# A change to a kernel

A Trainium2 kernel in raw Bass for eight cores. Each change is traced through the code before it is run; then its result is given, and at the end why.

## The inputs

From the reference program:

~~~python
D_MODEL = 1024
BATCH = 1
SEQ = 1024
DEPTH = 1
GRID_W = 64
CTX_LEN = 256
N_MLA_HEADS = 8
MLA_Q_RANK = 256
MLA_KV_RANK = 128
MLA_NOPE_DIM = 64
MLA_ROPE_DIM = 32
MLA_QK_DIM = MLA_NOPE_DIM + MLA_ROPE_DIM
MLA_V_DIM = 64
N_GLA_HEADS = 4
GLA_DK = 64
GLA_DV = 128
GLA_GATE_RANK = 16
GLA_GATE_NORM = 16.0
GLA_CHUNK = 64
D_FF = 2816
MACARON_WEIGHT = 0.5
Q_BLOCK = 128
ROPE_BASE = 10000.0
EPS = 1e-6
N_MOD = 9
D_MLA_OUT = N_MLA_HEADS * MLA_V_DIM
D_GLA_OUT = N_GLA_HEADS * GLA_DV
D_MIX = D_MLA_OUT + D_GLA_OUT
IN_SPLITS = (MLA_Q_RANK, MLA_KV_RANK + MLA_ROPE_DIM, N_GLA_HEADS * GLA_DK, N_GLA_HEADS * GLA_DK,
             D_GLA_OUT, D_GLA_OUT, 2 * GLA_GATE_RANK)
D_IN = 256 + 160 + 256 + 256 + 512 + 512 + 32
kernel_name = "hybrid_mla_gla_macaron_dit_block"
_drawn_inputs = setup_inputs
def setup_inputs(seed: int = 0) -> dict:
    key = jax.random.key(seed)
    ks = jax.random.split(key, 24)
    f32 = jnp.float32
    nrm = lambda k, shape, s: jax.random.normal(k, shape, f32) * s
    L, D = DEPTH, D_MODEL
    return {
        "x": nrm(ks[0], (BATCH, SEQ, D), 1.0),
        "c": nrm(ks[1], (BATCH, D), 1.0),
        "ctx": nrm(ks[2], (BATCH, CTX_LEN, D), 1.0),
        "c_ctx": nrm(ks[3], (D,), 1.0),
        "w_ada": nrm(ks[4], (L, D, N_MOD * D), 0.5 * D ** -0.5),
        "b_ada": nrm(ks[5], (L, N_MOD * D), 0.02),
        "norm_pre": 1.0 + nrm(ks[6], (L, 3, D), 0.05),
        "norm_post": 1.0 + nrm(ks[7], (L, 3, D), 0.05),
        "ffn1_w_in": nrm(ks[8], (L, D, 2 * D_FF), D ** -0.5),
        "ffn1_w_out": nrm(ks[9], (L, D_FF, D), D_FF ** -0.5),
        "ffn2_w_in": nrm(ks[10], (L, D, 2 * D_FF), D ** -0.5),
        "ffn2_w_out": nrm(ks[11], (L, D_FF, D), D_FF ** -0.5),
        "w_in": nrm(ks[12], (L, D, D_IN), D ** -0.5),
        "mla_q_norm": 1.0 + nrm(ks[13], (L, MLA_Q_RANK), 0.05),
        "mla_w_qb": nrm(ks[14], (L, MLA_Q_RANK, N_MLA_HEADS * MLA_QK_DIM), MLA_Q_RANK ** -0.5),
        "mla_kv_norm": 1.0 + nrm(ks[15], (L, MLA_KV_RANK), 0.05),
        "mla_w_kvb": nrm(ks[16], (L, MLA_KV_RANK, N_MLA_HEADS * (MLA_NOPE_DIM + MLA_V_DIM)), MLA_KV_RANK ** -0.5),
        "gla_w_a_fwd": nrm(ks[17], (L, GLA_GATE_RANK, N_GLA_HEADS * GLA_DK), GLA_GATE_RANK ** -0.5),
        "gla_b_a_fwd": nrm(ks[18], (L, N_GLA_HEADS * GLA_DK), 0.1),
        "gla_w_a_bwd": nrm(ks[19], (L, GLA_GATE_RANK, N_GLA_HEADS * GLA_DK), GLA_GATE_RANK ** -0.5),
        "gla_b_a_bwd": nrm(ks[20], (L, N_GLA_HEADS * GLA_DK), 0.1),
        "gla_norm": 1.0 + nrm(ks[21], (L, GLA_DV), 0.05),
        "w_out": nrm(ks[22], (L, D_MIX, D), D_MIX ** -0.5),
    }
def setup_inputs(seed=0):
    import zlib
    import numpy as np
    out = dict(_drawn_inputs(seed))
    spreads = {}
    factors = {'norm_post': 2.913,
     'mla_q_norm': 8.0,
     'mla_kv_norm': 8.0,
     'gla_b_a_fwd': 6.474,
     'gla_b_a_bwd': 6.363,
     'gla_norm': 20.797}
    for name, (base, spread) in spreads.items():
        noise = np.random.default_rng([zlib.crc32(name.encode()), seed]).standard_normal(out[name].shape)
        drawn = base * np.exp(spread * noise) if base else spread * noise
        out[name] = __import__('jax').numpy.asarray(drawn.astype(out[name].dtype))
    for name, factor in factors.items():
        out[name] = (out[name] * factor).astype(out[name].dtype)
    return out
~~~

## The kernel

This version passes the check below. Parts that the changes do not touch are left out, as marked.

~~~python
from contextlib import ExitStack
import numpy as np
import concourse.bass as bass
from concourse import mybir
CORES = 8
P = 128
D = 1024
DK = D // P
LAT = 1024
CTX = 256
TOK = LAT + CTX
FF = 2816
FJ = FF // P
HEADS, NOPE, ROPE, VD = 8, 64, 32, 64
# ... lines 15 to 18 left out
GRID_W = 64
EPS = 1e-6
GATE_NORM = 16.0
BANK = 512
# ... lines 23 to 35 left out
GROUPS = FF // 256
# ... lines 37 to 40 left out
def flat(ap):
    return ap.rearrange("p a b -> p (a b)")
def build(nc, x_t, cond, cond_cols, w_shift, w_ada, b_ada, pre, post, f1_in, f1_out, f2_in, f2_out, w_ks, w_tm, w_ow,
          rope_wa, consts_d, mask_d, gnorm_d, w_qb, w_kvb, w_out, out):
    with ExitStack() as ctx:
        def sem(name):
            return ctx.enter_context(nc.semaphore(name))
# ... lines 48 to 50 left out
        def put(name, shape, dt, at=None):
            size = int(np.prod(shape[1:])) * (1 if dt == U8 else 4)
            at = plan["at"] if at is None else at
            t = nc.alloc_sbuf_tensor_at(name, list(shape), dt, offset=at)
            plan["at"] = at + -(-size // 32) * 32
            assert plan["at"] <= end, (name, plan["at"] - end)
            return t
        bank = ctx.enter_context(nc.psum_tensor("bank", [P, 8, BANK], F32))
# ... lines 59 to 68 left out
        ident, tri = const_sb[:, 0:P], const_sb[:, P:3 * P].rearrange("p (a b) -> p a b", b=P)
# ... lines 70 to 78 left out
        def kb(n):
            return arena + n * 1024
# ... lines 81 to 121 left out
        h_tok = put("h_tok", [P, D], F32, at=kb(0))
# ... lines 123 to 187 left out
        wkv_hi = put("wkv_hi", [P, 2 * BANK], F32R, at=kb(153))
        wkv_lo = put("wkv_lo", [P, 2 * BANK], F32R)
# ... lines 190 to 193 left out
        wo_raw = put("wo_raw", [P, DK, D], F32, at=kb(40))
        wo_hi = put("wo_hi", [P, 3, D], F32R, at=kb(120))
        wo_lo = put("wo_lo", [P, 3, D], F32R)
        m_hi = put("m_hi", [P, DK, P], F32R, at=kb(27))
        m_lo = put("m_lo", [P, DK, P], F32R)
        rows = put("rows", [P, 3, D], F32, at=kb(177))
# ... lines 200 to 212 stand in the diff
        assert plan["at"] == kb(199)
        link_sem = {n: sem(f"{n}_link") for n in ("dve", "act", "pool")}
        count = {n: 0 for n in link_sem}
        def link(eng, name, ins):
            count[name] += 1
            ins.then_inc(link_sem[name], 1)
            eng.wait_ge(link_sem[name], count[name])
        EXP_LN = "natural_log_exp_and_others"
        consts_in = sem("consts_in")
        CONSTS = 16 * 4
        filled = sem("filled")
        CONST_FILLS = 3
        ada_in = [sem(f"ada_in{i}") for i in range(4)]
        ada_c_in, ada_c_cond_in, ada_c_silu, ada_c_mul, ada_c_sum = (
            sem(f"ada_c_{n}") for n in ("in", "cond_in", "silu", "mul", "sum"))
        cond_in, cond_silu, ada_mul, gains_done = (sem(n) for n in ("cond_in", "cond_silu", "ada_mul", "gains_done"))
        PARTS = (ada_a, ada_b)
        shift_mm, shift_out = sem("shift_mm"), sem("shift_out")
# ... lines 231 to 251 left out
        def shift_scalar(act):
            act.wait_ge(shift_mm, DK)
            act.activation(shift_rows[:, :], flat(bank[0:2, 4:6]), ACT.Copy).then_inc(shift_out, 1)
        def shift_vector(dve):
            dve.wait_ge(shift_mm, DK + 1)
            dve.tensor_tensor(mods[:, 0], bank[:, 3, 0:2 * DK].rearrange("p (k c) -> p k c", c=2), bada_sb[:, 0],
                              ALU.add).then_inc(gains_done, 1)
# ... lines 259 to 265 left out
        def ada_tile(dve, a, t):
# ... lines 267 to 273 left out
            for c in range(a.conds):
# ... lines 275 to 277 left out
                dve.tensor_tensor_reduce(out=a.junk[:, n % 2], in0=a.w[:, t % 4], in1=cond_all[c][:, :], scale=1.0,
                                         scalar=0.0, op0=ALU.mult, op1=ALU.add,
                                         accum_out=mods[:, m, k, c:c + 1]).then_inc(ada_mul, 1)
# ... lines 281 to 323 left out
        def ada_b_pool_mul(pool, n):
# ... lines 325 to 332 left out
            pool.tensor_tensor(ada_b_pool[:, n % 2], ada_b.w[:, 3], cond_all[c][:, :], ALU.mult).then_inc(ada_c_mul, 1)
# ... lines 334 to 342 left out
        def ada_c_pool(pool, n):
# ... lines 344 to 347 left out
            pool.tensor_tensor(ada_c_w[:, :], ada_c_w[:, :], ada_c_cond[:, :], ALU.mult).then_inc(ada_c_mul, 1)
# ... lines 349 to 354 left out
        class Norms:
            def __init__(self, n, room, steps, post_s, pre_s):
                self.room, self.steps, self.post_s, self.pre_s = room, steps, post_s, pre_s
                self.x_in = [sem(f"{n}_x_in{c}") for c in range(len(CHUNKS))]
                if self.posts():
                    self.added = (sem(f"{n}_added_even"), sem(f"{n}_added_odd"))
                self.hi, self.lo, self.squared, self.stat, self.rooted, self.scaled = (
                    sem(f"{n}_{x}") for x in ("hi", "lo", "squared", "stat", "rooted", "scaled"))
# ... lines 363 to 368 left out
        def norm_sum(pe, q, n, k):
# ... lines 370 to 373 left out
            pe.matmul(bank[:, norm_bank(q, n), 0:w], ones[:, :], norm_sq(q, n, k)[:, 0:w], start=(k == 0),
                      stop=(k == DK - 1)).then_inc(q.stat, 1)
# ... lines 376 to 378 left out
        def norm_square(act, q, n, k):
            kind, c = q.steps[n]
# ... lines 381 to 386 left out
            if n * DK + k >= 4 and not (q is n2 and n == 0):
                act.wait_ge(q.stat, n * DK + k - 3)
            act.activation(norm_sq(q, n, k)[:, 0:CHUNKS[c][1]], res[c][:, k], ACT.Square).then_inc(q.squared, 1)
        def norm_root(act, q, n):
            w = CHUNKS[q.steps[n][1]][1]
            act.wait_ge(q.stat, (n + 1) * DK)
# ... lines 393 to 404 left out
        def norm_scale(dve, q, n, k):
            kind, c = q.steps[n]
# ... lines 407 to 414 left out
            dve.scalar_tensor_tensor(out=y if kind == "post" else q.room.tmp[:, k % 2, 0:w], in0=y,
                                     scalar=gain[:, k, which:which + 1], in1=q.room.rstd[:, n % 2, 0:w],
                                     op0=ALU.mult, op1=ALU.mult).then_inc(q.scaled, 1)
        def norm_low(dve, q, n, k):
# ... lines 419 to 421 left out
            dve.scalar_tensor_tensor(out=a_lo[c][:, k], in0=q.room.tmp[:, k % 2, 0:w],
                                     scalar=mods[:, 3 * q.pre_s, k, which:which + 1],
                                     in1=a_hi[c][:, k].bitcast(F32), op0=ALU.add,
                                     op1=ALU.subtract).then_inc(q.lo, 1)
# ... lines 426 to 430 left out
        def pre_vector(dve, q, n, before=lambda k: None):
# ... lines 432 to 438 left out
        def post_vector(dve, q, n, before=lambda k: None):
# ... lines 440 to 473 left out
        def w1_low(dve, j, half, part=None):
# ... lines 475 to 477 left out
            ins = dve.tensor_tensor(w1_lo[:, half, x], w1_raw[:, half, x], w1_hi[:, half, x].bitcast(F32), ALU.subtract)
# ... lines 479 to 563 left out
        def ffn_scalar(act):
# ... lines 565 to 593 left out
            def last_hidden(c):
# ... lines 595 to 599 left out
                act.activation(u_f[:, x], bank[:, c, 0:w], ACT.Silu).then_inc(f_silu, 1)
# ... lines 601 to 608 left out
        def ffn_vector(dve, more):
# ... lines 610 to 613 left out
            def gated(j, half=None):
# ... lines 615 to 618 left out
                ins = dve.tensor_tensor(u_f[:, x], u_f[:, x], gate_value(1)[:, x], ALU.mult)
                if half != 0:
                    ins.then_inc(f_u, 1)
            def u_low(j, half=None):
# ... lines 623 to 625 left out
                ins = dve.tensor_tensor(u_lo[:, u_slot(j), x], u_f[:, x], u_hi[:, u_slot(j), x].bitcast(F32),
# ... lines 627 to 629 left out
            def last_gated(c):
# ... lines 631 to 634 left out
                dve.tensor_tensor(u_f[:, x], u_f[:, x], bank[:, 3 + c, 0:w], ALU.mult).then_inc(f_u, 1)
            def last_low(c):
# ... lines 637 to 639 left out
                dve.tensor_tensor(u_lo[:, u_slot(FJ - 1), x], u_f[:, x], u_hi[:, u_slot(FJ - 1), x].bitcast(F32),
                                  ALU.subtract).then_inc(f_u_lo, 1)
            def add(g, n):
# ... lines 643 to 647 left out
                else:
                    if n == 0:
                        dve.wait_ge(f_y_add, g * Y_STEPS)
                    ins = dve.tensor_tensor(y, y, acc, ALU.add)
# ... lines 652 to 689 left out
            for n in range(1, DK):
                add(PAIRS - 1, n)
# ... lines 692 to 694 left out
            post_vector(dve, n2, 0, before=lambda k: add(PAIRS - 1, DK + k))
            def add_last_chunk(k):
                for n in range(2 * k, min(2 * k + 2, DK)):
                    add(PAIRS - 1, 2 * DK + n)
            pre_vector(dve, n2, 1, before=add_last_chunk)
            for n in range(2, N2_STEPS):
                (post_vector if n2.steps[n][0] == "post" else pre_vector)(dve, n2, n)
        CTX_TILE = LAT // P
        def chunk_of(t):
# ... lines 704 to 709 stand in the diff
            [("gT", 0), ("zo", 0), ("tm", 0), ("kT", 0), ("ld", 0), ("ld", 1), ("tm", 1), ("lv", 0), ("ld", 2), ("G", 0),
             ("tm", 2), ("lv", 1), ("ld", 3), ("tm", 3), ("lv", 2), ("ld", 4)] +
            [("z", 1), ("z", 2), ("lv", 3), ("ld", 5), ("z", 3), ("R", 0), ("tm", 4)] + many("E", 1, 2, 3) +
            [("lv", 4), ("ld", 6), ("tm", 5), ("S", 0), ("z", 4), ("z", 5), ("lv", 5), ("ld", 7), ("tm", 6), ("z", 6),
             ("z", 7), ("lv", 6), ("R", 1), ("lv", 7), ("qd", 0), ("tm", 7)] + many("E", 4, 5, 6, 7) +
            [("kvs", 0), ("kvs", 1), ("tm", 8), ("T", 0), ("S", 1), ("z", 8), ("z", 9), ("kvs", 2), ("qT", 0), ("R", 2),
             ("wq", 0), ("wkv", 0), ("kvn", 0), ("tm", 9), ("rot", 0), ("K", 0), ("q", 0)] + many("E", 8, 9) +
            many("V", 0, 1) + [("s", 0)] + many("V", 2, 3) + [("max", 0), ("exp", 0), ("S", 2)] + many("V", 4, 5) +
# ... lines 718 to 732 stand in the diff
            elif kind == "tm":
                turn(("gv", i), 2 * (i % 2))
                turn(("gk", i), 2 * (i % 2) + 1)
            elif kind == "lv":
                turn(("lv", i, 0), 4)
                turn(("lv", i, 1), 5)
            elif kind in ("z", "E", "S", "T", "kvs", "V", "qT", "pv", "o"):
                turn((kind, i), 6 + six % 2)
                six += 1
            elif kind == "row":
                turn((kind, i, 0), 6)
                turn((kind, i, 1), 7)
        wide, wide_turns = 0, {}
        for kind, i in STEPS:
# ... lines 747 to 749 left out
        bank_full = [sem(f"bank_full{b}") for b in range(8)]
        bank_free = [sem(f"bank_free{b}") for b in range(8)]
        wide_full = [sem(f"wide_full{b}") for b in range(2)]
        wide_free = [sem(f"wide_free{b}") for b in range(2)]
# ... lines 754 to 758 left out
        def full(eng, name):
            b, n = turns[name]
            eng.wait_ge(bank_full[b], n + 1)
            return bank[:, b]
# ... lines 763 to 777 left out
        def wide_done(eng, name):
            g, n = wide_turns[name]
            eng.wait_ge(wide_full[g], n + 1)
            return flat(bank[:, 3 * g:3 * g + 3])
# ... lines 782 to 788 left out
        raw_in = [sem(f"raw_in{i}") for i in range(RAW)]
        TM_IN = 5
        tm_in = [sem(f"tm_in{i}") for i in range(TM_IN)]
        wq_in, wkv_in, mask_in, rope_in, gnorm_in = (sem(f"{n}_in") for n in ("wq", "wkv", "mask", "rope", "gnorm"))
        ow_hi_s, raw_hi, raw_lo, ow_mm, tm_hi_s, tm_lo_s, ga_out, own_ones, own_out, qa_scaled, gate_out = (
            sem(n) for n in ("ow_hi", "raw_hi", "raw_lo", "ow_mm", "tm_hi_s", "tm_lo_s", "ga_out", "own_ones", "own_out",
                             "qa_scaled", "gate_out"))
        zo_sp, zo_cum, lv_dif, lv_exp, lv_mul, diag_mul, qd_exp, qd_mul, z_sp, gla_r, kd_out, o_root = (
            sem(n) for n in ("zo_sp", "zo_cum", "lv_dif", "lv_exp", "lv_mul", "diag_mul", "qd_exp", "qd_mul", "z_sp", "gla_later",
                             "kd_out", "o_root"))
        kv_squared, kvn_out, kvn_hi_s, kvn_lo_s, wq_hi_s, wq_lo_s, wkv_hi_s, wkv_lo_s, qn_hi_s, qn_lo_s = (
            sem(n) for n in ("kv_squared", "kvn_out", "kvn_hi_s", "kvn_lo_s", "wq_hi_s", "wq_lo_s", "wkv_hi_s",
                             "wkv_lo_s", "qn_hi_s", "qn_lo_s"))
        q_raw, q_hi_s, q_lo_s, rot_hi, rot_lo, v_hi_s, k_hi_s, k_lo_s, s_max, p_hi_s, m_hi_s, m_lo_s = (
# ... lines 803 to 811 stand in the diff
        FFN1_DONE = PAIRS * Y_STEPS
# ... lines 813 to 820 stand in the diff
        wa = rope[0:2 * GRANK + 1, 0:2 * GATES]
        STAT = {"qa": 0, "decay": 8, "o": 16, "max": 24, "bias": 32, "sum": 40, "y": 48, "h": 49, "y2": 50}
        def stat(name, n=0, width=1):
            return stats[:, STAT[name] + n:STAT[name] + n + width]
        def split_of(l):
            if l < KS_LOADS:
# ... lines 827 to 861 left out
        def second_sync(sp):
# ... lines 863 to 884 left out
            sp.dma_start(gnorm_row[:, :], gnorm_d.partition_broadcast(P)).then_inc(gnorm_in, 16)
            full(sp, ("side", 2))
            sp.dma_start(mask_raw[:, :, :], mask_d).then_inc(mask_in, 16)
            sp.dma_start(wq_raw[:, :, :], w_qb).then_inc(wq_in, 16)
            full(sp, ("gk", 7))
            sp.dma_start(wkv_raw[:, :], w_kvb).then_inc(wkv_in, 16)
# ... lines 891 to 900 stand in the diff
            def g2_load(g):
# ... lines 902 to 916 stand in the diff
            def h(i):
                acc = claim(pe, ("h", i))
                pe.wait_ge(n2.rooted, 2)
                for k in range(4):
                    last = pe.transpose(acc[:, k * P:(k + 1) * P], res[0][:, 4 * i + k, 0:P], ident)
                last.then_inc(b_full(("h", i)), 1)
            def kv_or_side(name, c, m):
# ... lines 924 to 927 left out
                x = slice(m * P, (m + 1) * P)
# ... lines 929 to 1063 left out
            def K(pr):
# ... lines 1065 to 1071 left out
                last.then_inc(w_full(("K", pr)), 1)
# ... lines 1073 to 1091 left out
            def pv(h):
# ... lines 1093 to 1102 left out
                last.then_inc(b_full(("pv", h)), 1)
            def row(i):
                pe.wait_ge(gains_done, 4)
                col = (gain_post[:, 1], gain_pre[:, 2], mods[:, 6], gain_post[:, 2])[i]
                for half in range(2):
                    acc = claim(pe, ("row", i, half))
                    for k in range(4):
                        last = pe.matmul(acc[:, k * P:(k + 1) * P],
                                         col[:, 4 * half + k, 0:1].to_broadcast([P, P]), ident, start=True, stop=True)
                    last.then_inc(b_full(("row", i, half)), 1)
            def turned(acc, src):
                for k in range(DK):
                    last = pe.transpose(acc[:, k * P:(k + 1) * P], src[:, k * P:(k + 1) * P], ident)
                return last
            def mT(_):
# ... lines 1118 to 1120 left out
                turned(acc, mix).then_inc(w_full(("mT", 0)), 1)
# ... lines 1122 to 1130 left out
            for kind, i in PROJ + STEPS:
                if (kind, i) == ("side", 0):
                    norm_step(pe, n2, 4)
                if (kind, i) == ("kv", 1):
                    norm_step(pe, n2, 5)
                do.get(kind, skip)(i)
            assert wide % 2 == 0
            pe.wait_ge(wide_free[0], wide // 2)
            y = flat(bank[:, 0:2])
            for k in range(DK):
                pe.wait_ge(wo_lo_s, k + 1)
                pe.wait_ge(m_lo_s, 1)
                for c in range(2):
                    x = slice(c * BANK, (c + 1) * BANK)
# ... lines 1145 to 1162 stand in the diff
            def turn2(g):
                pe.wait_ge(u2_s, g + 1)
                acc = bank[:, 2 + g % 2]
                if g >= 2:
                    pe.wait_ge(u2_lo_s, g - 1)
                for i in range(2):
                    last = pe.transpose(acc[:, i * P:(i + 1) * P], u2[:, g % 2, i * P:(i + 1) * P], ident)
# ... lines 1170 to 1177 stand in the diff
                                      (g2_hi[:, g % 2, i, x], g2_lo[g % G_SLOTS][:, i, x]), g == 0 and i == 0,
                                      g == GROUPS - 1 and i == 1)
                last.then_inc(y2_mm, 1)
            for b in (6, 7):
                pe.wait_ge(bank_free[b], had[b])
            for g in range(GROUPS):
# ... lines 1184 to 1188 left out
            turn2(GROUPS - 1)
            project2(GROUPS - 2)
            project2(GROUPS - 1)
        def second_scalar(act):
            def copy(dst, src):
                return act.activation(dst, src, ACT.Copy)
# ... lines 1195 to 1201 left out
            def h(i):
# ... lines 1203 to 1206 left out
                copy(h_tok[:, i * BANK:(i + 1) * BANK], src).then_inc(b_free(("h", i)), 1)
            def kv(c):
                t0, w, _ = CHUNKS[c]
                src = full(act, ("kv", c))
                copy(kvx[:, t0:t0 + w], src[:, 0:w]).then_inc(b_free(("kv", c)), 1)
            def side_(c):
                t0, w, _ = CHUNKS[c]
                src = full(act, ("side", c))
                copy(side[0:2 * GRANK, t0:t0 + w], src[0:2 * GRANK, 0:w]).then_inc(ga_out, 1)
            def oa(_):
                src = full(act, ("oa", 0))
                copy(own[:, 0:BANK], src).then_inc(own_out, 1)
# ... lines 1219 to 1225 left out
            def ts(k):
# ... lines 1227 to 1229 left out
                copy(tm_hi[:, k], tm_raw[:, k]).then_inc(tm_hi_s, 1)
            def gT(_):
                src = full(act, ("gT", 0))
                copy(flat(gq[:, :, :]), src[:, 0:2 * P]).then_inc(b_free(("gT", 0)), 1)
            def kT(_):
                src = full(act, ("kT", 0))
                copy(flat(gk[:, :, :]), src[:, 0:2 * P]).then_inc(b_free(("kT", 0)), 1)
            def zo_(_):
                src = full(act, ("zo", 0))
                softplus(flat(zo[:, :, :]), src).then_inc(zo_sp, 1)
            def tm(t):
# ... lines 1241 to 1245 left out
                copy(kv_tok(t)[:, GATES:], src).then_inc(b_free(("gv", t)), 1)
                src = full(act, ("gk", t))
                copy(kv_tok(t)[:, 0:GATES], src[:, 0:GATES]).then_inc(b_free(("gk", t)), 1)
# ... lines 1249 to 1253 left out
            def qd(_):
                act.wait_ge(zo_cum, 2)
                act.activation(flat(zo[:, :, :]), flat(cum[:, :, :]), ACT.Exp, scale=1 / GATE_NORM).then_inc(qd_exp, 1)
# ... lines 1257 to 1272 left out
            def kvs(c):
                t0, w, _ = CHUNKS[c]
                if c == 0:
# ... lines 1276 to 1278 left out
                    act.activation(kv_sq[:, :], kvx[:, :], ACT.Square).then_inc(kv_squared, 1)
# ... lines 1280 to 1283 left out
            def wq(_):
                act.wait_ge(wq_in, 16)
                full(act, ("gk", 7))
                copy(wq_hi[:, :, :], wq_raw[:, :, :]).then_inc(wq_hi_s, 1)
            def wkv(_):
# ... lines 1289 to 1292 left out
                copy(wkv_hi[:, :], wkv_raw[:, :]).then_inc(wkv_hi_s, 1)
            def qT(_):
                freed(act, ("qT", 0))
                copy(qn_hi[:, :, :], qn[:, :, :]).then_inc(qn_hi_s, 1)
            def kvn(_):
                act.wait_ge(kvn_out, 1)
                copy(kvn_hi[:, :], kvx[:, :]).then_inc(kvn_hi_s, 1)
            def q(_):
                src = wide_done(act, ("q", 0))[:, 0:HEADS * P]
                copy(flat(q_f[0:NOPE]), src[0:NOPE]).then_inc(q_raw, 1)
                wide_freed(act, ("q", 0))
                copy(q_hi[0:QK], q_f[0:QK]).then_inc(q_hi_s, 1)
            def rot(_):
                for c in range(NCH):
                    freed(act, ("side", c))
                for slot in range(2):
                    copy(k_hi[NOPE:QK, slot], side[NOPE:QK, :]).then_inc(rot_hi, 1)
            def V(t):
                src = full(act, ("V", t))
                copy(v_hi[:, t], src).then_inc(v_hi_s, 1)
            def K(pr):
# ... lines 1314 to 1317 left out
                for hh in range(2):
                    copy(k_hi[0:NOPE, hh], src[hh * NOPE:(hh + 1) * NOPE, 0:TOK]).then_inc(k_hi_s, 1)
            def exp(h):
# ... lines 1321 to 1324 left out
                act.activation(probs[:, h % 2], src, ACT.Exp, scale=SCALE, bias=stat("bias", h),
                               accum_out=stat("sum", h)).then_inc(w_free(("s", h)), 1)
            def t_(h):
# ... lines 1328 to 1330 left out
                copy(p_hi[h % 2][:, :], src).then_inc(p_hi_s, 1)
# ... lines 1332 to 1340 left out
            def row(i):
                if i == 0:
                    freed(act, ("o", 0))
                for half in range(2):
                    src = full(act, ("row", i, half))
                    dst = rows[:, i] if i < 3 else row_last[:, :]
                    copy(dst[:, half * BANK:(half + 1) * BANK], src).then_inc(b_free(("row", i, half)), 1)
            def mT(_):
                src = wide_done(act, ("mT", 0))[:, 0:D]
                copy(flat(m_hi[:, :, :]), src).then_inc(m_hi_s, 1)
            def wo(k):
# ... lines 1352 to 1354 left out
                if k >= 3:
                    act.wait_ge(wo_mm, k - 2)
                copy(wo_hi[:, k % 3], wo_raw[:, k]).then_inc(wo_hi_s, 1)
# ... lines 1358 to 1362 left out
            def own_high(r):
# ... lines 1364 to 1367 left out
                copy(hi, src).then_inc(ow_hi_s, 1)
# ... lines 1369 to 1412 left out
            for kind, i in STEPS:
                do.get(kind, skip)(i)
            for k in range(2, DK):
                wo(k)
            def g1_high(g):
                loaded(act, g1_in, g)
                if g == 1:
# ... lines 1420 to 1426 stand in the diff
                    act.wait_ge(wo_mm, DK)
                if g >= 2:
                    act.wait_ge(y2_mm, g - 1)
                copy(g2_hi[:, g % 2], g2_raw[g % G_SLOTS][:, :, :]).then_inc(g2_hi_s, 1)
# ... lines 1431 to 1448 stand in the diff
                    act.wait_ge(u2_s, g - 1)
                act.activation(gate2[:, g % 2], bank[:, g % 2, 0:2 * P], ACT.Silu).then_inc(gate2_s, 1)
            def u2_high(g):
                act.wait_ge(t2_mm, g + 1)
                if g >= 2:
                    act.wait_ge(y2_mm, g - 1)
# ... lines 1455 to 1470 stand in the diff
                return dve.tensor_tensor(dst, src, hi.bitcast(F32), ALU.subtract)
            def side_(c):
                t0, w, _ = CHUNKS[c]
                src = full(dve, ("side", c))
                dve.wait_ge(ga_out, c + 1)
                r, sine = slice(NOPE, QK), slice(QK, P)
# ... lines 1477 to 1481 left out
                link(dve, "dve", dve.tensor_tensor(dst, src[r, 0:w], rope[r, t0:t0 + w], ALU.mult))
                link(dve, "dve", dve.tensor_tensor(src[r, 0:w], src[sine, 0:w], rope[sine, t0:t0 + w], ALU.mult))
                dve.tensor_tensor(dst, dst, src[r, 0:w], ALU.add).then_inc(b_free(("side", c)), 1)
            def oa(_):
                freed(dve, ("oa", 0))
                dve.tensor_scalar(q_a, q_a, stat("qa"), None, ALU.mult).then_inc(qa_scaled, 1)
            def ts(k):
                dve.wait_ge(tm_hi_s, k + 1)
                minus(tm_lo[:, k], tm_raw[:, k], tm_hi[:, k]).then_inc(tm_lo_s, 1)
            def zo_(_):
# ... lines 1492 to 1494 left out
                dve.scalar_tensor_tensor(out=logs, in0=src, scalar=0.0, in1=flat(zo[:, :, :]), op0=ALU.min,
                                         op1=ALU.subtract).then_inc(b_free(("zo", 0)), 1)
# ... lines 1497 to 1501 left out
                dve.tensor_tensor_scan(after[:, ::-1], keep[:, 1:2 * P + 1][:, ::-1], logs[:, 2 * P:][:, ::-1], 0.0,
                                       ALU.mult, ALU.add).then_inc(zo_cum, 1)
# ... lines 1504 to 1535 left out
            def G(_):
# ... lines 1537 to 1540 left out
                dve.scalar_tensor_tensor(out=g, in0=g, scalar=GDK ** -0.5, in1=gain, op0=ALU.mult,
                                         op1=ALU.mult).then_inc(gate_out, 1)
            def qd(_):
                dve.wait_ge(qd_exp, 1)
                q_of = q_dec[:, :, :].rearrange("p (a b) t -> p a b t", b=2)
                for d in range(2):
                    for hh in range(2):
                        r = slice(64 * hh, 64 * hh + 64)
                        dve.tensor_tensor(q_of[64 * d:64 * d + 64, :, hh], zo[r, 2 * d:2 * d + 2], gq[r],
                                          ALU.mult).then_inc(qd_mul, 1)
            def z(t):
# ... lines 1552 to 1557 left out
                dve.scalar_tensor_tensor(out=la[:, i], in0=src, scalar=0.0, in1=zt[:, t % 2], op0=ALU.min,
                                         op1=ALU.subtract).then_inc(b_free(("z", t)), 1)
            def R(c):
# ... lines 1561 to 1575 left out
                own_sum = gla_tf1 if c else gla_tot
# ... lines 1577 to 1580 left out
            def E(t):
# ... lines 1582 to 1587 left out
                for d in range(2):
                    e = decayed[:, t % 2, d * GATES:(d + 1) * GATES].rearrange("p (h k) -> p h k", k=GDK)
                    dve.scalar_tensor_tensor(out=kd[:, i, :, d], in0=k_of, scalar=flag(d, t), in1=e, op0=ALU.mult,
                                             op1=ALU.mult).then_inc(kd_out, 1)
            def S(c):
# ... lines 1593 to 1599 left out
                elif c == 1:
                    freed(dve, ("T", 0))
                    for h in range(GH):
                        ins = dve.scalar_tensor_tensor(out=state[:, h], in0=state[:, h], scalar=stat("decay", h),
                                                       in1=src[:, h * GDV:(h + 1) * GDV], op0=ALU.mult, op1=ALU.add)
                else:
                    ins = dve.tensor_tensor(whole, whole, src, ALU.add)
                ins.then_inc(b_free(("S", c)), 1)
            def o(_):
# ... lines 1609 to 1612 left out
                for h in range(GH):
                    x = slice(h * GDV, (h + 1) * GDV)
                    ins = dve.scalar_tensor_tensor(out=mix[:, GH * GDV + h * GDV:GH * GDV + (h + 1) * GDV],
# ... lines 1616 to 1618 left out
            def kvn(_):
                for c in range(NCH):
                    freed(dve, ("kvs", c))
                dve.scalar_tensor_tensor(out=kvx[:, :], in0=kvx[:, :], scalar=qk_norm[:, 2:3], in1=kv_r[:, :],
                                         op0=ALU.mult, op1=ALU.mult).then_inc(kvn_out, 1)
                dve.wait_ge(kvn_hi_s, 1)
                minus(kvn_lo[:, :], kvx[:, :], kvn_hi[:, :]).then_inc(kvn_lo_s, 1)
            def wq(_):
                dve.wait_ge(wq_hi_s, 1)
                minus(wq_lo[:, :, :], wq_raw[:, :, :], wq_hi[:, :, :]).then_inc(wq_lo_s, 1)
            def wkv(_):
                dve.wait_ge(wkv_hi_s, 1)
                minus(wkv_lo[:, :], wkv_raw[:, :], wkv_hi[:, :]).then_inc(wkv_lo_s, 1)
            def qT(_):
# ... lines 1633 to 1638 left out
                minus(qn_lo[:, :, :], qn[:, :, :], qn_hi[:, :, :]).then_inc(qn_lo_s, 1)
            def q(_):
# ... lines 1641 to 1647 left out
                dve.tensor_tensor(q_f[r], q_f[r], src[r], ALU.add).then_inc(w_free(("q", 0)), 1)
                dve.wait_ge(q_hi_s, 1)
                minus(q_lo[0:QK], q_f[0:QK], q_hi[0:QK]).then_inc(q_lo_s, 1)
            def V(t):
                src = full(dve, ("V", t))
                dve.wait_ge(v_hi_s, t + 1)
                minus(v_lo[:, t], src, v_hi[:, t]).then_inc(b_free(("V", t)), 1)
            def K(pr):
                src = wide_done(dve, ("K", pr))
                for hh in range(2):
                    dve.wait_ge(k_hi_s, 2 * pr + hh + 1)
                    minus(k_lo[0:NOPE, hh], src[hh * NOPE:(hh + 1) * NOPE, 0:TOK], k_hi[0:NOPE, hh])\
                        .then_inc(w_free(("K", pr)) if hh else k_lo_s, 1)
            def maximum(h):
                src = wide_done(dve, ("s", h))[:, 0:TOK]
                link(dve, "dve", dve.tensor_reduce(stat("max", h), src, AX.X, ALU.max))
                dve.tensor_scalar(stat("bias", h), stat("max", h), -SCALE, None, ALU.mult).then_inc(s_max, 1)
            def t_(h):
                src = wide_done(dve, ("t", h))[:, 0:TOK]
                dve.wait_ge(p_hi_s, h + 1)
                minus(p_lo[h % 2][:, :], src, p_hi[h % 2][:, :]).then_inc(w_free(("t", h)), 1)
            def pv(h):
# ... lines 1670 to 1674 left out
                dve.scalar_tensor_tensor(out=mix[:, x], in0=src[:, VD:2 * VD], scalar=stat("sum", h), in1=mix[:, x],
                                         op0=ALU.mult, op1=ALU.add).then_inc(b_free(("pv", h)), 1)
            def mT(_):
                src = wide_done(dve, ("mT", 0))[:, 0:D]
                dve.wait_ge(m_hi_s, 1)
                minus(flat(m_lo[:, :, :]), src, flat(m_hi[:, :, :])).then_inc(m_lo_s, 1)
            def wo(k):
                dve.wait_ge(wo_hi_s, k + 1)
                minus(wo_lo[:, k % 3], wo_raw[:, k], wo_hi[:, k % 3]).then_inc(wo_lo_s, 1)
            def skip(_):
                pass
            do = {"side": side_, "oa": oa, "ts": ts, "zo": zo_, "ld": ld, "lv": lv, "G": G, "qd": qd, "z": z, "R": R,
                  "E": E, "S": S, "o": o, "kvn": kvn, "wq": wq, "wkv": wkv, "qT": qT, "q": q, "V": V, "K": K,
                  "max": maximum, "t": t_, "pv": pv, "mT": mT, "wo": wo}
            for kind, i in PROJ + STEPS:
                do.get(kind, skip)(i)
            for k in range(2, DK):
                wo(k)
            def row_in(i):
# ... lines 1694 to 1717 stand in the diff
                if g >= 2:
                    dve.wait_ge(t2_mm, g - 1)
                dve.tensor_tensor(u2[:, g % 2], gate2[:, g % 2], bank[:, g % 2, 2 * P:], ALU.mult).then_inc(u2_s, 1)
            def u2_low(g):
                dve.wait_ge(u2_hi_s, g + 1)
                minus(flat(u2_lo[:, g % 2]), bank[:, 2 + g % 2, 0:2 * P], flat(u2_hi[:, g % 2])).then_inc(u2_lo_s, 1)
# ... lines 1724 to 1739 stand in the diff
                if l < KS_LOADS:
                    pool.wait_ge(raw_in[l % RAW], 16 * (l // RAW + 1))
                    pool.tensor_copy(hi, src).then_inc(raw_hi, 1)
                    pool.wait_ge(raw_hi, l + 1)
                else:
                    pool.wait_ge(ow_hi_s, l - KS_LOADS + 1)
                pool.tensor_tensor(lo, src, hi.bitcast(F32), ALU.subtract).then_inc(raw_lo, 1)
# ... lines 1747 to 1772 left out
            for l in range(LEVELS):
# ... lines 1774 to 1778 left out
                f, b = (halves(flat(diff[:, l % 2, 2 * d:2 * d + 2]), s) for d in range(2))
                q, k, ql, kl = (halves(flat(x), s) for x in (gq[:, :, :], gk[:, :, :], q_lev[:, l % 2], k_lev[:, l % 2]))
                pool.tensor_tensor(ql[:, :, 1], q[:, :, 1], f[:, :, 1], ALU.mult)
                pool.tensor_tensor(ql[:, :, 0], q[:, :, 0], b[:, :, 0], ALU.mult)
                pool.tensor_tensor(kl[:, :, 0], k[:, :, 0], f[:, :, 0], ALU.mult)
                pool.tensor_tensor(kl[:, :, 1], k[:, :, 1], b[:, :, 1], ALU.mult).then_inc(lv_mul, 1)
            for slot in range(2):
# ... lines 1786 to 1804 stand in the diff
            def x_load(c):
                t0, w, _ = CHUNKS[c]
                sp.dma_start(res[c][:, :, :], x_t[:, :, t0:t0 + w]).then_inc(n1.x_in[c], 16)
            sp.dma_start(cond_col[:, :, :], cond_cols).then_inc(cond_in, 16)
            for c in range(2):
                sp.dma_start(cond_all[c][:, :], cond[c].partition_broadcast(P)).then_inc(cond_in, 16)
# ... lines 1811 to 1902 left out
    at = np.cumsum([0, QRANK, KVRANK, ROPE, GATES, GATES, GH * GDV, GH * GDV, 2 * GRANK])
# ... lines 1904 to 1925 left out
    for core in range(CORES):
# ... lines 1927 to 1938 left out
def rope_table():
    t = np.arange(LAT, dtype=np.float32)
    freq = (np.float32(10000.0) ** (-np.arange(0, ROPE // 2, 2, dtype=np.float32) / np.float32(ROPE // 2)))
    row, col = np.floor(t / GRID_W).astype(np.float32), (t % GRID_W).astype(np.float32)
# ... lines 1943 to 1960 left out
~~~

## The check

Each version is built for the chip and then run in the instruction-level simulator with its race detector on. The run must end, and the outputs must be finite and agree with the reference within bounds. A version can fail by a data race, a semaphore race, a deadlock, NaN or inf, wrong values, a read of memory that it has not written, or a refusal by the build. The simulator fills memory that was never written with NaN and refuses most reads of bytes that still belong to an earlier tile.

## Change 1, to the kernel above

~~~diff
--- before.py
+++ after.py
@@ -200,13 +200,14 @@
         row_last = put("row_last", [P, D], F32, at=kb(35))
         tmp = put("tmp", [P, D], F32, at=kb(4))
         G_SLOTS = 4
-        g1_raw, g1_lo = ([put(f"g1_{n}{i}", [P, DK, BANK], dt, at=kb((72, 88, 144, 40)[i])) for i in range(G_SLOTS)]
+        g1_raw, g1_lo = ([put(f"g1_{n}{i}", [P, DK, BANK], dt, at=kb((153, 11, 72, 88)[i])) for i in range(G_SLOTS)]
                          for n, dt in (("raw", F32), ("lo", F32R)))
         g1_hi = [put(f"g1_hi{i}", [P, DK, BANK], F32R, at=kb((104, 56)[i])) for i in range(2)]
-        g2_raw, g2_lo = ([put(f"g2_{n}{i}", [P, 2, D], dt, at=kb((160, 168, 11, 19)[i])) for i in range(G_SLOTS)]
+        g2_raw, g2_lo = ([put(f"g2_{n}{i}", [P, 2, D], dt, at=kb((169, 144, 40, 48)[i])) for i in range(G_SLOTS)]
                          for n, dt in (("raw", F32), ("lo", F32R)))
         g2_hi = put("g2_hi", [P, 2, 2, D], F32R, at=kb(120))
         gate2 = put("gate2", [P, 2, 2 * P], F32, at=kb(8))
+        sq_junk = put("sq_junk", [P, D], F32, at=kb(193))
         u2 = put("u2", [P, 2, 2 * P], F32, at=kb(193))
         u2_hi = put("u2_hi", [P, 2, 2, P], F32R)
         u2_lo = put("u2_lo", [P, 2, 2, P], F32R)
@@ -704,6 +705,7 @@
             return 0 if t < 4 else 1 if t < 8 else 2
         def many(kind, *n):
             return [(kind, i) for i in n]
+        ROWS_AT = {4: (0, 1), 6: (2, 3)}
         PROJ = many("h", 0, 1) + [("kv", 0), ("side", 0), *many("ts", *range(DK)), ("oa", 0), ("kv", 1), ("side", 1),
                                   ("og", 0), ("kv", 2), ("side", 2)]
         STEPS = (
@@ -718,15 +720,14 @@
             [("s", 1)] + many("V", 6, 7) + [("max", 1), ("exp", 1)] + many("V", 8, 9) + [("K", 1), ("t", 0), ("o", 0)] +
             [x for h in range(2, HEADS) for x in [("s", h), ("max", h)] +
              ([("K", h // 2 + 1), ("exp", h), ("pv", h - 2), ("t", h - 1)] if h % 2 and h < HEADS - 1 else
-              [("exp", h), ("t", h - 1), ("pv", h - 2)])] +
-            [("t", HEADS - 1), ("pv", HEADS - 2), ("wo", 0), ("wo", 1), ("pv", HEADS - 1), ("mT", 0), ("row", 0)])
-        LATE = many("row", 1, 2, 3)
+              [("exp", h), *many("row", *ROWS_AT.get(h, ())), ("t", h - 1), ("pv", h - 2)])] +
+            [("t", HEADS - 1), ("pv", HEADS - 2), ("wo", 0), ("wo", 1), ("pv", HEADS - 1), ("mT", 0)])
         turns, had = {}, [0] * 8
         def turn(name, b):
             turns[name] = b, had[b]
             had[b] += 1
         six = 0
-        for kind, i in PROJ + STEPS + LATE:
+        for kind, i in PROJ + STEPS:
             if kind in ("h", "kv", "side", "oa", "og", "gT", "zo", "kT"):
                 turn((kind, i), {"h": i, "kv": (2, 0, 2)[i], "side": (3, 1, 3)[i], "oa": 4, "og": 5, "gT": 4, "zo": 5,
                                  "kT": 4}[kind])
@@ -803,9 +804,9 @@
             sem(n) for n in ("q_raw", "q_hi_s", "q_lo_s", "rot_hi", "rot_lo", "v_hi_s", "k_hi_s", "k_lo_s", "s_max",
                              "p_hi_s", "m_hi_s", "m_lo_s"))
         wo_in, wo_hi_s, wo_lo_s, wo_mm = (sem(f"wo_{n}") for n in ("in", "hi", "lo", "mm"))
-        own_root, own_sum, aT_mm = (sem(n) for n in ("own_root", "own_sum", "aT_mm"))
-        g1_hi_s, g1_lo_dve, g1_lo_pool, g2_hi_s, g2_lo_s, h2_mm, gate2_s, u2_s, t2_mm, u2_hi_s, u2_lo_s, y2_mm = (
-            sem(n) for n in ("g1_hi_s", "g1_lo_dve", "g1_lo_pool", "g2_hi_s", "g2_lo_s", "h2_mm", "gate2_s", "u2_s",
+        own_sq, own_root, own_sum, aT_mm = (sem(n) for n in ("own_sq", "own_root", "own_sum", "aT_mm"))
+        g1_hi_s, g1_lo_s, g2_hi_s, g2_lo_s, h2_mm, gate2_s, u2_s, t2_mm, u2_hi_s, u2_lo_s, y2_mm = (
+            sem(n) for n in ("g1_hi_s", "g1_lo_s", "g2_hi_s", "g2_lo_s", "h2_mm", "gate2_s", "u2_s",
                              "t2_mm", "u2_hi_s", "u2_lo_s", "y2_mm"))
         stored = sem("stored")
         KS_LOADS, LOADS = 4, 20
@@ -813,8 +814,7 @@
         g_in = [(raw_in[i], -(-(LOADS - i) // RAW)) for i in range(RAW)]
         g_in += [(tm_in[i], -(-(DK - i) // TM_IN)) for i in range(2)]
         g1_in, g2_in = g_in[:G_SLOTS], g_in[G_SLOTS:]
-        def g1_dve(g):
-            return 6 if g else 2
+        HALVES = (slice(0, DK // 2), slice(DK // 2, DK))
         def loaded(eng, slots, g):
             s, before = slots[g % G_SLOTS]
             eng.wait_ge(s, 16 * (before + g // G_SLOTS + 1))
@@ -891,10 +891,7 @@
             freed(sp, ("o", 0))
             for k in range(DK):
                 sp.dma_start(wo_raw[:, k], w_out[k]).then_inc(wo_in, 16)
-            full(sp, ("pv", HEADS - 1))
             def g1_load(g):
-                if g == G_SLOTS - 1:
-                    sp.wait_ge(wo_lo_s, DK)
                 if g >= G_SLOTS:
                     sp.wait_ge(h2_mm, g - G_SLOTS + 1)
                 sp.dma_start(g1_raw[g % G_SLOTS][:, :, :], f2_in[g]).then_inc(g1_in[g % G_SLOTS][0], 16)
@@ -902,15 +899,24 @@
                 if g >= G_SLOTS:
                     sp.wait_ge(y2_mm, g - G_SLOTS + 1)
                 sp.dma_start(g2_raw[g % G_SLOTS][:, :, :], f2_out[g]).then_inc(g2_in[g % G_SLOTS][0], 16)
+            wide_done(sp, ("K", HEADS // 2 - 1))
             g1_load(0)
+            g2_load(0)
+            wide_done(sp, ("s", HEADS - 1))
             g1_load(1)
-            g2_load(0)
-            for g in range(GROUPS):
-                if g + 2 < GROUPS:
-                    g1_load(g + 2)
-                if g + 1 < GROUPS:
-                    g2_load(g + 1)
-            sp.wait_ge(own_sum, 3)
+            full(sp, ("pv", HEADS - 1))
+            g1_load(2)
+            g2_load(1)
+            g1_load(3)
+            sp.wait_ge(wo_lo_s, DK)
+            g2_load(2)
+            g2_load(3)
+            g1_load(G_SLOTS)
+            for g in range(G_SLOTS + 1, GROUPS):
+                g1_load(g)
+                g2_load(g - 1)
+            g2_load(GROUPS - 1)
+            sp.wait_ge(own_sum, 4)
             sp.dma_start(out, h_tok[:, :]).then_inc(stored, 16)
             sp.wait_ge(stored, 16)
         def second_tensor(pe):
@@ -1145,18 +1151,21 @@
                     last = split3(pe, y[:, x], (m_hi[:, k], m_lo[:, k]), (wo_hi[:, k % 3, x], wo_lo[:, k % 3, x]),
                                   k == 0, k == DK - 1)
                 last.then_inc(wo_mm, 1)
-            for _, i in LATE:
-                row(i)
-            pe.wait_ge(own_sum, 2)
-            turned(flat(bank[:, 3:5]), tmp).then_inc(aT_mm, 1)
+            for x in range(2):
+                pe.wait_ge(own_sum, x + 2)
+                for k in range(4):
+                    last = pe.transpose(bank[:, 3 + x, k * P:(k + 1) * P], tmp[:, x * BANK + k * P:x * BANK + (k + 1) * P],
+                                        ident)
+                last.then_inc(aT_mm, 1)
             def hidden2(g):
                 acc = bank[:, g % 2]
-                pe.wait_ge(m_lo_s, 2)
                 if g >= 2:
                     pe.wait_ge(u2_s, g - 1)
-                pe.wait_ge(g1_lo_dve, g + 1)
-                pe.wait_ge(g1_lo_pool, g + 1)
                 for k in range(DK):
+                    if k % 4 == 0:
+                        if g == 0:
+                            pe.wait_ge(m_lo_s, 2 + k // 4)
+                        pe.wait_ge(g1_lo_s, 2 * g + 1 + k // 4)
                     last = split3(pe, acc, (m_hi[:, k], m_lo[:, k]), (g1_hi[g % 2][:, k], g1_lo[g % G_SLOTS][:, k]),
                                   k == 0, k == DK - 1)
                 last.then_inc(h2_mm, 1)
@@ -1170,8 +1179,8 @@
                 last.then_inc(t2_mm, 1)
             def project2(g):
                 pe.wait_ge(u2_lo_s, g + 1)
-                pe.wait_ge(g2_lo_s, g + 1)
                 for i in range(2):
+                    pe.wait_ge(g2_lo_s, 2 * g + 1 + i)
                     for c in range(2):
                         x = slice(c * BANK, (c + 1) * BANK)
                         last = split3(pe, bank[:, 6 + c], (u2_hi[:, g % 2, i], u2_lo[:, g % 2, i]),
@@ -1420,7 +1429,8 @@
                     act.wait_ge(wo_lo_s, DK)
                 if g >= 2:
                     act.wait_ge(h2_mm, g - 1)
-                copy(g1_hi[g % 2][:, :, :], g1_raw[g % G_SLOTS][:, :, :]).then_inc(g1_hi_s, 1)
+                for x in HALVES:
+                    copy(g1_hi[g % 2][:, x], g1_raw[g % G_SLOTS][:, x]).then_inc(g1_hi_s, 1)
             def g2_high(g):
                 loaded(act, g2_in, g)
                 if g == 0:
@@ -1431,18 +1441,18 @@
             g1_high(0)
             y = flat(bank[:, 0:2])
             act.wait_ge(wo_mm, DK)
-            link(act, "act", act.activation(tmp[:, :], y, ACT.Square, accum_out=stat("y")))
+            act.activation(sq_junk[:, :], y, ACT.Square, accum_out=stat("y")).then_inc(own_sq, 1)
+            act.wait_ge(own_sq, 1)
             root("y", D).then_inc(own_root, 1)
-            row(1)
-            row(2)
+            g2_high(0)
             act.wait_ge(own_sum, 1)
-            link(act, "act", act.activation(tmp[:, :], h_tok[:, :], ACT.Square, accum_out=stat("h")))
+            link(act, "act", act.activation(sq_junk[:, :], h_tok[:, :], ACT.Square, accum_out=stat("h")))
             root("h", D).then_inc(own_root, 1)
-            row(3)
+            act.preload_act_table_set("silu_and_others")
+            for x in range(2):
+                act.wait_ge(aT_mm, x + 1)
+                copy(flat(m_hi[:, HALVES[x]]), bank[:, 3 + x]).then_inc(m_hi_s, 1)
             g1_high(1)
-            act.wait_ge(aT_mm, 1)
-            copy(flat(m_hi[:, :, :]), flat(bank[:, 3:5])).then_inc(m_hi_s, 1)
-            act.preload_act_table_set("silu_and_others")
             def gate(g):
                 act.wait_ge(h2_mm, g + 1)
                 if g >= 2:
@@ -1455,16 +1465,18 @@
                 copy(flat(u2_hi[:, g % 2]), bank[:, 2 + g % 2, 0:2 * P]).then_inc(u2_hi_s, 1)
             for g in range(GROUPS):
                 gate(g)
+                if g >= 1:
+                    u2_high(g - 1)
                 if g + 2 < GROUPS:
                     g1_high(g + 2)
-                if g >= 1:
-                    u2_high(g - 1)
-                g2_high(g)
+                if g + 1 < GROUPS:
+                    g2_high(g + 1)
             u2_high(GROUPS - 1)
             act.wait_ge(y2_mm, GROUPS)
             y = flat(bank[:, 6:8])
             act.preload_act_table_set(EXP_LN)
-            link(act, "act", act.activation(tmp[:, :], y, ACT.Square, accum_out=stat("y2")))
+            act.activation(sq_junk[:, :], y, ACT.Square, accum_out=stat("y2")).then_inc(own_sq, 1)
+            act.wait_ge(own_sq, 2)
             root("y2", D).then_inc(own_root, 1)
         def second_vector(dve):
             def minus(dst, src, hi):
@@ -1694,24 +1706,33 @@
                 for half in range(2):
                     freed(dve, ("row", i, half))
             def g1_low(g):
-                dve.wait_ge(g1_hi_s, g + 1)
-                x = slice(0, g1_dve(g))
-                minus(g1_lo[g % G_SLOTS][:, x], g1_raw[g % G_SLOTS][:, x], g1_hi[g % 2][:, x]).then_inc(g1_lo_dve, 1)
+                for i, x in enumerate(HALVES):
+                    dve.wait_ge(g1_hi_s, 2 * g + i + 1)
+                    minus(g1_lo[g % G_SLOTS][:, x], g1_raw[g % G_SLOTS][:, x], g1_hi[g % 2][:, x]).then_inc(g1_lo_s, 1)
+            def g2_low(g):
+                dve.wait_ge(g2_hi_s, g + 1)
+                for i in range(2):
+                    minus(g2_lo[g % G_SLOTS][:, i], g2_raw[g % G_SLOTS][:, i], g2_hi[:, g % 2, i]).then_inc(g2_lo_s, 1)
+            g1_low(0)
             y = flat(bank[:, 0:2])
+            dve.wait_ge(own_sq, 1)
+            row_in(0)
+            link(dve, "dve", dve.tensor_tensor(tmp[:, :], y, rows[:, 0], ALU.mult))
             dve.wait_ge(own_root, 1)
-            row_in(0)
-            link(dve, "dve", dve.scalar_tensor_tensor(out=tmp[:, :], in0=y, scalar=stat("y"), in1=rows[:, 0],
-                                                      op0=ALU.mult, op1=ALU.mult))
-            dve.tensor_tensor(h_tok[:, :], h_tok[:, :], tmp[:, :], ALU.add).then_inc(own_sum, 1)
-            g1_low(0)
-            dve.wait_ge(own_root, 2)
+            dve.scalar_tensor_tensor(out=h_tok[:, :], in0=tmp[:, :], scalar=stat("y"), in1=h_tok[:, :], op0=ALU.mult,
+                                     op1=ALU.add).then_inc(own_sum, 1)
             row_in(1)
             row_in(2)
-            link(dve, "dve", dve.scalar_tensor_tensor(out=tmp[:, :], in0=h_tok[:, :], scalar=stat("h"), in1=rows[:, 1],
-                                                      op0=ALU.mult, op1=ALU.mult))
-            dve.tensor_tensor(tmp[:, :], tmp[:, :], rows[:, 2], ALU.add).then_inc(own_sum, 1)
-            dve.wait_ge(m_hi_s, 2)
-            minus(flat(m_lo[:, :, :]), flat(bank[:, 3:5]), flat(m_hi[:, :, :])).then_inc(m_lo_s, 1)
+            dve.wait_ge(own_sum, 1)
+            link(dve, "dve", dve.tensor_tensor(tmp[:, :], h_tok[:, :], rows[:, 1], ALU.mult))
+            dve.wait_ge(own_root, 2)
+            for x in range(2):
+                cols = slice(x * BANK, (x + 1) * BANK)
+                dve.scalar_tensor_tensor(out=tmp[:, cols], in0=tmp[:, cols], scalar=stat("h"), in1=rows[:, 2, cols],
+                                         op0=ALU.mult, op1=ALU.add).then_inc(own_sum, 1)
+            for x in range(2):
+                dve.wait_ge(m_hi_s, x + 2)
+                minus(flat(m_lo[:, HALVES[x]]), bank[:, 3 + x], flat(m_hi[:, HALVES[x]])).then_inc(m_lo_s, 1)
             def gated(g):
                 dve.wait_ge(h2_mm, g + 1)
                 dve.wait_ge(gate2_s, g + 1)
@@ -1724,16 +1745,18 @@
             g1_low(1)
             for g in range(GROUPS):
                 gated(g)
+                if g >= 1:
+                    u2_low(g - 1)
+                g2_low(g)
                 if g + 2 < GROUPS:
                     g1_low(g + 2)
-                if g >= 1:
-                    u2_low(g - 1)
             u2_low(GROUPS - 1)
+            row_in(3)
+            dve.wait_ge(own_sq, 2)
+            link(dve, "dve", dve.tensor_tensor(tmp[:, :], flat(bank[:, 6:8]), row_last[:, :], ALU.mult))
             dve.wait_ge(own_root, 3)
-            row_in(3)
-            link(dve, "dve", dve.scalar_tensor_tensor(out=tmp[:, :], in0=flat(bank[:, 6:8]), scalar=stat("y2"),
-                                                      in1=row_last[:, :], op0=ALU.mult, op1=ALU.mult))
-            dve.tensor_tensor(h_tok[:, :], h_tok[:, :], tmp[:, :], ALU.add).then_inc(own_sum, 1)
+            dve.scalar_tensor_tensor(out=h_tok[:, :], in0=tmp[:, :], scalar=stat("y2"), in1=h_tok[:, :], op0=ALU.mult,
+                                     op1=ALU.add).then_inc(own_sum, 1)
         def second_pool(pool):
             def part(l):
                 hi, lo, src = split_of(l)
@@ -1786,19 +1809,6 @@
                 pool.wait_ge(rot_hi, slot + 1)
                 pool.tensor_tensor(k_lo[NOPE:QK, slot], side[NOPE:QK, :], k_hi[NOPE:QK, slot].bitcast(F32),
                                    ALU.subtract).then_inc(rot_lo, 1)
-            def g1_low(g):
-                pool.wait_ge(g1_hi_s, g + 1)
-                x = slice(g1_dve(g), DK)
-                pool.tensor_tensor(g1_lo[g % G_SLOTS][:, x], g1_raw[g % G_SLOTS][:, x],
-                                   g1_hi[g % 2][:, x].bitcast(F32), ALU.subtract).then_inc(g1_lo_pool, 1)
-            g1_low(0)
-            g1_low(1)
-            for g in range(GROUPS):
-                if g + 2 < GROUPS:
-                    g1_low(g + 2)
-                pool.wait_ge(g2_hi_s, g + 1)
-                pool.tensor_tensor(g2_lo[g % G_SLOTS][:, :, :], g2_raw[g % G_SLOTS][:, :, :],
-                                   g2_hi[:, g % 2].bitcast(F32), ALU.subtract).then_inc(g2_lo_s, 1)
         block = ctx.enter_context(nc.Block())
         @block.sync
         def _(sp):
~~~

### Trace

**Step 1, the hunks.**
- Layout: the g1 slots move to kb 153, 11, 72, 88. The g2 slots move to 169, 144, 40, 48. `sq_junk` is new at 193.
- `ROWS_AT` puts rows 0,1 in head 4 and rows 2,3 in head 6, on banks 6 and 7. `LATE` is gone.
- Semaphores: `own_sq` is new, and `g1_lo_s` replaces the dve/pool pair. `HALVES` is new.
- SP: the loads are reordered and start after `("K", 3)`, `("s", 7)` and `("pv", 7)`. The final wait is `own_sum` 4.
- PE: the transpose of `tmp` is split over banks 3 and 4. `hidden2` and `project2` wait by halves.
- ACT: `g1_high` works by halves, the squares go to `sq_junk`, `g2_high(0)` moves early, and the loop order changes.
- DVE: it takes all of `g1_low` and `g2_low`, and the norm arithmetic is reassociated.
- Pool: its tail is removed.

**Step 2, layout.** A g1 slot is 8·512·4 = 16 KiB: 153–169, 11–27, 72–88, 88–104. A g2 slot is 8 KiB: 169–177, 144–152, 40–48, 48–56. The rest: `g1_hi` 104–120 and 56–72, `g2_hi` 120–136, `rows` 177–189, `m_hi`/`m_lo` 27–35, `row_last` 35–39, `tmp` 4–8, `gate2` 8–10. None of these live buffers overlap. `sq_junk` takes 193–197, but the following `u2` has its own `at`, so `u2_hi` is 195–197, `u2_lo` 197–199, and `assert plan["at"] == kb(199)` still holds.

**Step 3, rows in mid-attention: can the banks deadlock?** Turn numbers and PE order both follow PROJ + STEPS. At head 4 PE does s4, row 0, row 1, t3, pv2. Row 0 claims banks 6 and 7 after pv0 and pv1, which DVE frees in its order before max 4. Row 1 waits for ACT's row 0 copies. ACT runs these after exp 4, which needs s4 and max 4, and neither depends on row 1. Then pv2 claims a bank that ACT has freed. Rows do not touch `six` or `wide`. The later `bank_free[b] >= had[b]` counts the same turns, each chained by the previous release, so different engines incrementing one semaphore stay ordered.

**Step 4, do the early row writes hit live bytes?** `rows` is written from head 4, after `freed(act, ("o", 0))`; `row_last` (35–39) is written in head 6, before s7. Their earlier occupants are declared in lines left out. The printed lines show no live buffer there. This stays open as a risk, not a finding.

**Step 5, early loads.** Slot g1 0 covers `wkv_hi`/`wkv_lo` (153–161). V 0–9 and K 0–3 use them; `wide_done(sp, ("K", HEADS // 2 - 1))` follows the last such matmul, and PE matmuls complete in program order. What lies in 161–177 and in 11–27 (loaded after s7) is in omitted lines. Slots 72–104 and 144–152 load after pv7, as those same bytes did before. g2 slots 2 and 3 cover `wo_raw[0..3]`; `sp.wait_ge(wo_lo_s, DK)` closes them, since the low step follows the high step.

**Step 6, `g1_hi[0]` lost an implied wait.** The load of g1 0 no longer implies pv7. However, ACT reaches `g1_high(0)` only after `wo(7)`, which waits `wo_mm` 5. PE issues wo after mT and pv7, so 104–120 is as free as before. `g1_hi[1]` at 56–72 waits `wo_lo_s` DK. `g2_hi` waits `wo_mm` DK at g=0.

**Step 7, own chain.** ACT squares banks 0,1 and increments `own_sq` to 1. DVE reads them only after that, so there is no ACT/DVE bank collision. `tmp = y*rows[0]` is linked, then `own_root` 1, then `h_tok` is written and `own_sum` is 1. ACT reads `h_tok` after `own_sum` 1; DVE waits for it too before overwriting `tmp`. The product is linked, `own_root` 2 is awaited, and the halves raise `own_sum` to 2 and 3. The scaling by a per-token scalar commutes with the row multiply, so the values are the same up to rounding.

**Step 8, transposes.** PE waits `own_sum` 2 for bank 3 and 3 for bank 4. mT's readers of banks 3–5 finished at `m_lo_s` 1. ACT copies half x after `aT_mm` x+1, giving `m_hi_s` 2 and 3. DVE waits x+2, giving `m_lo_s` 2 and 3. ACT on bank 4 beside DVE on bank 3 is a different bank. PE waits 2 at k=0 and 3 at k=4. hidden2(0) overwrites bank 0 only after DVE's linked read of y. The Copy runs after the silu preload; the Trainium skill says cheap functions such as copy appear in every activation table set.

**Step 9, g1 counts.** ACT gives 2 per g; DVE waits 2g+i+1: g=0 waits 1,2; g=5 waits 11,12; g=10 waits 21,22. PE waits 2g+1+k//4, the same numbers on `g1_lo_s`. Raw and lo share bytes, but hi half x is complete before lo half x is written. Overwriting `g1_hi` waits `h2_mm` g−1, which follows the PE wait on DVE's low part. The g2 low counts 2g+1+i match likewise, with `g2_hi_s` once per g.

**Step 10, does ACT's new `g2_high(g+1)` close a cycle?** At trip g it waits `y2_mm` ≥ g, that is project2(g−1). At g=5 that is project2(4). It needs `u2_lo_s` 5, from `u2_high(4)` (just issued by ACT) and DVE `u2_low(4)`, plus `g2_low(4)` from the preceding trip. hidden2(6) needs g1_high(6) and g1_low(6), both from trip 4; turn2(5) needs gated(5), already possible. PE's loop body is left out; its tail, turn2(10), project2(9), project2(10), indicates a lag of two for project2. No edge returns to ACT's waiting instruction. At g=0, `g2_high(1)` waits on no y2. At g=9, `g2_high(10)` waits 9, project2(8), reachable in trip 10.

**Step 11, SP loop.** g1_load(4) waits `h2_mm` 1; g1_load(5) waits 2, then g2_load(4) waits `y2_mm` 1. For g=10: `h2_mm` 7, then `y2_mm` 6; the last g2 load waits 7. hidden2(2) and hidden2(3) have their weights preloaded, and project2(0) needs only slot 0. The loads stay ahead of their consumers.

**Step 12, `sq_junk` against `u2`.** The h square is linked before ACT's gate(0), which DVE's u2 write follows. The y2 square waits `y2_mm` 11, so u2 and `u2_hi` are fully read. DVE reads banks 6,7 after `own_sq` 2, and `own_root` 3 guards the scalar. `own_sum` then reaches 1+2+1 = 4, what SP waits for. Each new DVE instruction takes at most one PSUM tensor input, all starting at partition 0.

**Step 13, removed Pool tail.** Every wait on `g1_lo_dve` and `g1_lo_pool` is replaced, and `g2_lo_s` is now raised by DVE alone. No wait is left without an increment.

**Step 14, weighing.** Counts, banks and orders close. The riskiest new access is the mid-attention write of `row_last` and `rows`, whose former owners are not printed; among visible ones it is the load over `wkv_hi`/`wkv_lo`, closed by `wide_done(sp, ("K", HEADS // 2 - 1))`. The forecast is a pass; should that be wrong, a data race on an arena range comes first.

Verdict before the run: it passes the check (chance of passing: 73 in 100).

### Result

The version passed the check. It also gave the right result on a Trainium2 chip.

## Why change 1 passed

A near version failed with a data race:

~~~text
PsumBankConflict: PSUM bank conflict (core 0): DVE READ(bank) and the earlier Activation READ(bank) both use PSUM bank 0, partitions 0-31, and nothing orders them: the earlier instruction is Activation instruction #587 and engine DVE is only synchronized with Activation instructions through #586.
Prior Instruction I-2226 : ACT Activation wait:S[wo_mm]>=8 out=[dt.float32@sq_junk_192_set:[[1024, 128], [1, 1024]], dt.float32@stats_58_set+48:[[64, 128], [1, 1]]] in=[dt.float32@bank_set:[[4096, 128], [1, 1024]], 0, 1, 0] func=ActivationFunctionType.Square  update:S[act_link]++1
[cut]
~~~

From that version to this one:

~~~diff
--- before.py
+++ after.py
@@ -805,5 +805,5 @@
                              "p_hi_s", "m_hi_s", "m_lo_s"))
         wo_in, wo_hi_s, wo_lo_s, wo_mm = (sem(f"wo_{n}") for n in ("in", "hi", "lo", "mm"))
-        own_root, own_sum, aT_mm = (sem(n) for n in ("own_root", "own_sum", "aT_mm"))
+        own_sq, own_root, own_sum, aT_mm = (sem(n) for n in ("own_sq", "own_root", "own_sum", "aT_mm"))
         g1_hi_s, g1_lo_s, g2_hi_s, g2_lo_s, h2_mm, gate2_s, u2_s, t2_mm, u2_hi_s, u2_lo_s, y2_mm = (
             sem(n) for n in ("g1_hi_s", "g1_lo_s", "g2_hi_s", "g2_lo_s", "h2_mm", "gate2_s", "u2_s",
@@ -1442,5 +1442,6 @@
             y = flat(bank[:, 0:2])
             act.wait_ge(wo_mm, DK)
-            link(act, "act", act.activation(sq_junk[:, :], y, ACT.Square, accum_out=stat("y")))
+            act.activation(sq_junk[:, :], y, ACT.Square, accum_out=stat("y")).then_inc(own_sq, 1)
+            act.wait_ge(own_sq, 1)
             root("y", D).then_inc(own_root, 1)
             g2_high(0)
@@ -1475,5 +1476,6 @@
             y = flat(bank[:, 6:8])
             act.preload_act_table_set(EXP_LN)
-            link(act, "act", act.activation(sq_junk[:, :], y, ACT.Square, accum_out=stat("y2")))
+            act.activation(sq_junk[:, :], y, ACT.Square, accum_out=stat("y2")).then_inc(own_sq, 1)
+            act.wait_ge(own_sq, 2)
             root("y2", D).then_inc(own_root, 1)
         def second_vector(dve):
@@ -1714,5 +1716,5 @@
             g1_low(0)
             y = flat(bank[:, 0:2])
-            dve.wait_ge(wo_mm, DK)
+            dve.wait_ge(own_sq, 1)
             row_in(0)
             link(dve, "dve", dve.tensor_tensor(tmp[:, :], y, rows[:, 0], ALU.mult))
@@ -1751,5 +1753,5 @@
             u2_low(GROUPS - 1)
             row_in(3)
-            dve.wait_ge(y2_mm, GROUPS)
+            dve.wait_ge(own_sq, 2)
             link(dve, "dve", dve.tensor_tensor(tmp[:, :], flat(bank[:, 6:8]), row_last[:, :], ALU.mult))
             dve.wait_ge(own_root, 3)
~~~

The easiest place to break was the new early read of `y`. The old kernel let DVE read banks 0 and 1 only after `own_root` 1, which ACT raises after its Square. This version has DVE form `y*rows[:, 0]` before the root, so that wait no longer covers the read.

The near version used `dve.wait_ge(wo_mm, DK)` there. ACT's Square waits on the same count (`wait:S[wo_mm]>=8`), so both reads follow PE but neither follows the other. The message names ACT I-2226 (instruction #587) and a DVE read of bank 0, partitions 0-31, with DVE synchronized only through #586. The DVE instruction is likely the `tensor_tensor` into `tmp`. Read against read counts: the PSUM skill page makes any two engines on one bank and quadrant a collision, and says it was measured on the chip.

Here the Square itself carries `.then_inc(own_sq, 1)`, and DVE waits `own_sq` 1. The increment fires on completion, so the reads cannot overlap. At the tail, ACT and DVE both waited on `y2_mm`; `own_sq` 2 orders banks 6 and 7 the same way. The near run's message names only the first conflict, so the second is read from the code. ACT's own waits on `own_sq` keep the order that `link` gave between the accumulated statistic and `root`.

The trace in hindsight. The forecast was right. Step 7 decided it: DVE reads banks 0 and 1 only after `own_sq` 1; step 12 did the same for banks 6 and 7 with `own_sq` 2. Step 14 ranked layout above the bank reads, though the near run shows the reads were the sharper risk. Steps 4 and 5 left open the former owners of `rows`, `row_last`, 161–177 and 11–27. Step 10 inferred the PE loop body from its tail. The pass settles those doubts for the simulator, and the chip gave the right result.

To carry over. When a PSUM read is moved ahead of a wait on another reader's result, check that the two readers are ordered with each other: a shared wait on the matmul orders both after PE and, if they are two engines on one bank and quadrant, leaves a bank conflict between them.
